# A change to a kernel

A Trainium2 kernel in Tile. Each change is traced through the code before it is run; then its result is given, and at the end why.

## The inputs

From the reference program:

~~~python
D_MODEL = 2048
BATCH = 1
SEQ = 256
DEPTH = 1
EPS = 1e-6
ROPE_THETA = 10000.0
Q_BLOCK = 128
MLA_HEADS = 8
MLA_Q_RANK = 768
MLA_KV_RANK = 512
MLA_NOPE = 128
MLA_ROPE = 64
MLA_V = 128
MLA_QK = MLA_NOPE + MLA_ROPE
DIFF_HEADS = 8
DIFF_HD = 64
DIFF_VD = 2 * DIFF_HD
PEER_HEADS = 8
PEER_NKEYS = 128
PEER_EXPERTS = PEER_NKEYS * PEER_NKEYS
PEER_QDIM = 256
PEER_HALF = PEER_QDIM // 2
PEER_TOPK = 16
PEER_CHUNK = 128
OFF_CQ = 0
OFF_CKV = OFF_CQ + MLA_Q_RANK
OFF_KR = OFF_CKV + MLA_KV_RANK
OFF_DQ = OFF_KR + MLA_ROPE
OFF_DK = OFF_DQ + DIFF_HEADS * 2 * DIFF_HD
OFF_DV = OFF_DK + DIFF_HEADS * 2 * DIFF_HD
OFF_GATE = OFF_DV + DIFF_HEADS * DIFF_VD
IN_COLS = OFF_GATE + 2 * D_MODEL
DEPTH_2 = 2
RET_HEADS = 4
RET_HEAD_DIM = D_MODEL // 2 // RET_HEADS
RET_WIDTH = RET_HEADS * RET_HEAD_DIM
CONV_WIDTH = D_MODEL - RET_WIDTH
CONV_K = 3
RET_CHUNK = 128
EVEN_IN = 4 * RET_WIDTH + 4 * CONV_WIDTH
ATTN_HEAD_DIM = 64
ATTN_Q_HEADS = D_MODEL // ATTN_HEAD_DIM
WINDOW = 128
def setup_inputs(seed=0):
    out = dict(first_inputs(seed))
    for name, value in second_inputs(seed + 1).items():
        if name != "x":
            out[name + "_2"] = value
    return out
def setup_inputs(seed=0):
    import zlib
    import numpy as np
    out = dict(_drawn_inputs(seed))
    spreads = {}
    factors = {'b_gate': 4.206,
     'g_cq': 5.305,
     'g_ckv': 3.95,
     'od_norm_w_2': 8.0,
     'od_q_norm_w_2': 8.0,
     'od_k_norm_w_2': 8.0,
     'od_sinks_2': 56.242}
    for name, (base, spread) in spreads.items():
        noise = np.random.default_rng([zlib.crc32(name.encode()), seed]).standard_normal(out[name].shape)
        drawn = base * np.exp(spread * noise) if base else spread * noise
        out[name] = __import__('jax').numpy.asarray(drawn.astype(out[name].dtype))
    for name, factor in factors.items():
        out[name] = (out[name] * factor).astype(out[name].dtype)
    return out
~~~

## The kernel

This version passes the check below. Parts that the changes do not touch are left out, as marked.

~~~python
import math
from collections import deque
from contextlib import ExitStack
import numpy as np
import concourse.bacc as bacc
import concourse.bass as bass
import concourse.tile as tile
from concourse import mybir
from concourse.bass_utils import run_bass_kernel_spmd
from concourse.masks import make_identity
F32 = mybir.dt.float32
F32R = mybir.dt.float32r
F16 = mybir.dt.float16
U32 = mybir.dt.uint32
AF = mybir.ActivationFunctionType
ALU = mybir.AluOpType
AX = mybir.AxisListType
PSUM = bass.MemoryType.PSUM
P = 128
T = 256
D = 2048
EPS = 1e-6
NEG = -1e30
LAMBDA_INIT = 0.8 - 0.6 * math.exp(-0.3 * 0)
GSCALE = 2.0 ** 15
GAINS = [("g_norm1", 16), ("g_cq", 6), ("g_ckv", 4), ("g_norm2", 16), ("g_final", 16),
         ("ev_norm", 16), ("od_norm", 16), ("g_subln", 1)]
GOFF = {}
_o = 0
for _n, _k in GAINS:
    GOFF[_n] = _o
    _o += _k
NGAIN = _o
LOOK = 3
GT = 8
class Builder:
    def __init__(self, tc, d, ctx):
        self.tc, self.nc, self.d, self.ctx = tc, tc.nc, d, ctx
        pool = lambda name, bufs, **kw: ctx.enter_context(tc.tile_pool(name=name, bufs=bufs, **kw))
        self.cst = pool("cst", 1)
        self.sl = pool("sl", 1)
        self.rawp = pool("rawp", 4)
        self.hip = pool("hip", 4)
        self.lop = pool("lop", 4)
        self.evp = pool("evp", 6)
        self.smp = pool("smp", 4)
        self.accp = pool("accp", 4, space=PSUM)
        self.trp = pool("trp", 2, space=PSUM)
        self.sdp = pool("sdp", 2, space=PSUM)
        self.queue = deque()
        self.tasks = []
        self.credit = 0.0
        self.now = 0
        self.seq = 0
        self.plan = []
        self.ready = {}
        self.nprep = 0
        self.ncons = 0
    def slot(self, tag, shape, dt=F32, name=None):
        return self.sl.tile(shape, dt, tag=tag, name=name or tag)
    def pair(self, tag, dt, name):
        t = self.slot(tag, [P, 32, T], dt, name=name)
        return t[:, 0:16], t[:, 16:32]
    def ev(self, shape=(P, 512), dt=F32):
        return self.evp.tile(list(shape), dt, tag="ev", name="ev")
    def at(self, shape=(P, 512), dt=F32):
        return self.atp.tile(list(shape), dt, tag="at", name="at")
    def acc(self):
        return self.accp.tile([P, 512], F32, tag="acc", name="acc")
    def tr(self):
        return self.trp.tile([P, 512], F32, tag="tr", name="tr")
    def sd(self):
        return self.sdp.tile([P, 512], F32, tag="sd", name="sd")
    def small(self, n, tag, dt=F32, bufs=None):
        return self.smp.tile([P, n], dt, tag=tag, name=tag, **({"bufs": bufs} if bufs else {}))
    def add_plan(self, w):
        nb, kc, _, kk, n = w.shape
        step = 2 if n <= 512 else 1
        for b in range(nb):
            for c in range(kc):
                for k0 in range(0, kk, step):
                    self.plan.append((w[b, c][:, k0:min(kk, k0 + step)], min(step, kk - k0), n))
    def prep(self, upto):
        nc = self.nc
        while self.nprep < min(upto, len(self.plan)):
            src, ks, n = self.plan[self.nprep]
            raw = self.rawp.tile([P, ks, n], F32, tag="raw", name="raw")
            nc.sync.dma_start(raw, src)
            hi = self.hip.tile([P, ks, n], F32R, tag="hi", name="hi")
            lo = self.lop.tile([P, ks, n], F32R, tag="lo", name="lo")
            nc.scalar.activation(hi, raw, AF.Copy)
            nc.vector.tensor_tensor(lo, raw, hi.bitcast(F32), op=ALU.subtract)
            self.ready[self.nprep] = [(hi[:, k], lo[:, k]) for k in range(ks)]
            self.nprep += 1
    def next_part(self):
        self.prep(self.ncons + 1 + LOOK)
        parts = self.ready.pop(self.ncons)
        self.ncons += 1
        return parts
    def spawn(self, gen, label=""):
        if gen is None:
            return
        self.seq += 1
        self.advance([gen, 0, self.seq, label, True], new=True)
    def later(self, fn, label=""):
        self.seq += 1
        self.queue.append((fn, self.seq, label))
    def advance(self, task, new=False):
        try:
            wait = next(task[0])
            task[1] = self.now + (wait or 1)
            if new:
                self.tasks.append(task)
        except StopIteration:
            if not new:
                self.tasks.remove(task)
    def tick(self, rate=0.0):
        self.now += 1
        for task in list(self.tasks):
            if task[1] <= self.now:
                self.advance(task)
        self.credit = min(self.credit + rate, 2.0)
        while self.credit >= 1.0 and self.queue:
            fn, seq, label = self.queue[0]
            if any(t[2] < seq and t[4] for t in self.tasks):
                break
            self.credit -= 1.0
            self.queue.popleft()
            self.advance([fn(), 0, seq, label, False], new=True)
    def settle(self):
        while any(t[4] for t in self.tasks):
            self.tick()
    def flush(self, label=None):
        busy = lambda: (any(label is None or t[3] == label for t in self.tasks)
                        or any(label is None or l == label for _, _, l in self.queue))
        while busy():
            self.tick(1.0)
    def dense(self, w, lhs, evac, rate=0.5):
        nc = self.nc
        nb, kc, _, kk, n = w.shape
        for b in range(nb):
            accs = [self.acc() for _ in range(2)]
            k = 0
            while k < kc * kk:
                if b == 0 and k >= (kc - 1) * kk:
                    self.settle()
                for wh, wl in self.next_part():
                    for t in range(2):
                        xh, xl = lhs(k, t)
                        o = accs[t][:, :n]
                        nc.tensor.matmul(o, xh, wh, start=(k == 0), stop=False)
                        nc.tensor.matmul(o, xh, wl, start=False, stop=False)
                        nc.tensor.matmul(o, xl, wh, start=False, stop=(k == kc * kk - 1))
                    k += 1
                self.tick(rate)
            for t in range(2):
                self.spawn(evac(b, t, accs[t][:, :n]))
    def rsqrt(self, out, ss, n, div, mul=None):
        nc = self.nc
        v = self.small(n, "rs_v")
        y = self.small(n, "rs_y")
        q = self.small(n, "rs_q")
        nc.vector.tensor_scalar(v, ss, 1.0 / div, EPS, op0=ALU.mult, op1=ALU.add)
        nc.gpsimd.tensor_tensor(y, v, self.mhalf[:, :n], op=ALU.pow)
        nc.vector.tensor_tensor(q, y, y, op=ALU.mult)
        nc.vector.tensor_tensor(q, q, v, op=ALU.mult)
        nc.vector.tensor_scalar(q, q, -0.5, 1.5, op0=ALU.mult, op1=ALU.add)
        if mul is None:
            nc.vector.tensor_tensor(out, y, q, op=ALU.mult)
        else:
            nc.vector.scalar_tensor_tensor(out, y, mul, q, op0=ALU.mult, op1=ALU.mult)
    def transpose4(self, row, n=4):
        ps = self.tr()
        for j in range(n):
            self.nc.tensor.transpose(ps[:, j * P:(j + 1) * P], row[:, j * P:(j + 1) * P], self.ident)
        return ps.rearrange("p (k t) -> p k t", t=P)[:, :n]
    def split_evac(self, ps, hi, lo, gain=None, scale=1.0, row_gain=None):
        nc = self.nc
        n = ps.shape[1]
        if gain is not None:
            u = self.at([P, n, P])
            nc.vector.tensor_tensor(u, ps, gain.unsqueeze(2).to_broadcast([P, n, P]), op=ALU.mult)
            nc.scalar.activation(hi, u, AF.Copy)
            nc.vector.tensor_tensor(lo, u, hi.bitcast(F32), op=ALU.subtract)
        elif isinstance(scale, float) and scale == 1.0:
            nc.scalar.activation(hi, ps, AF.Copy)
            nc.vector.tensor_tensor(lo, ps, hi.bitcast(F32), op=ALU.subtract)
        else:
            nc.scalar.activation(hi, ps, AF.Copy, scale=scale)
            nc.vector.scalar_tensor_tensor(lo, ps, scale, hi.bitcast(F32), op0=ALU.mult, op1=ALU.subtract)
    def row_to_lhs(self, row, HI, LO, kt, t, n=4, gain=None, scale=1.0):
        ps = self.transpose4(row, n)
        s = slice(t * P, (t + 1) * P)
        self.split_evac(ps, HI[:, kt:kt + n, s], LO[:, kt:kt + n, s],
                        None if gain is None else gain[:, kt:kt + n], scale)
    def rope(self, u, H, half, cos, sin, out):
        nc = self.nc
        w = H * 2 * half
        v = lambda a: a.rearrange("p (h s d) -> p h s d", s=2, d=half)
        m1, m2 = self.at([P, w]), self.at([P, w])
        cb = cos.unsqueeze(1).to_broadcast([P, 2 * H, half])
        sb = sin.unsqueeze(1).to_broadcast([P, 2 * H, half])
        f = lambda a: a.rearrange("p (h d) -> p h d", d=half)
        nc.vector.tensor_tensor(f(m1), f(u), cb, op=ALU.mult)
        nc.vector.tensor_tensor(f(m2), f(u), sb, op=ALU.mult)
        self.rope_combine(m1, m2, half, out)
    def rope_combine(self, m1, m2, half, out):
        nc = self.nc
        v = lambda a: a.rearrange("p (h s d) -> p h s d", s=2, d=half)
        a, b = v(m1), v(m2)
        nc.vector.tensor_tensor(out[:, :, 0], a[:, :, 0], b[:, :, 1], op=ALU.subtract)
        nc.vector.tensor_tensor(out[:, :, 1], a[:, :, 1], b[:, :, 0], op=ALU.add)
    def softmax_bank(self, ps, nh, W, mask, scale, sink=None):
        nc = self.nc
        s = self.at([P, nh, W])
        pv = ps.rearrange("p (h w) -> p h w", w=W)
        if isinstance(scale, float):
            nc.vector.scalar_tensor_tensor(s, pv, scale, mask.unsqueeze(1).to_broadcast([P, nh, W]),
                                           op0=ALU.mult, op1=ALU.add)
        else:
            for h in range(nh):
                nc.vector.scalar_tensor_tensor(s[:, h], pv[:, h], scale[h], mask, op0=ALU.mult, op1=ALU.add)
        nm = self.small(nh, "sm_nm")
        sm = self.small(nh, "sm_s")
        if sink is None:
            nc.vector.tensor_reduce(nm, s, axis=AX.X, op=ALU.max, negate=True)
        else:
            mx = self.small(nh, "sm_mx")
            nc.vector.tensor_reduce(mx, s, axis=AX.X, op=ALU.max)
            nc.vector.tensor_tensor(mx, mx, sink, op=ALU.max)
            nc.vector.tensor_scalar(nm, mx, -1.0, None, op0=ALU.mult)
        for h in range(nh):
            nc.scalar.activation(s[:, h], s[:, h], AF.Exp, bias=nm[:, h:h + 1], accum_out=sm[:, h:h + 1])
        if sink is not None:
            es = self.small(nh, "sm_es")
            nc.vector.tensor_tensor(es, sink, nm, op=ALU.add)
            nc.scalar.activation(es, es, AF.Exp)
            nc.vector.tensor_tensor(sm, sm, es, op=ALU.add)
        rr = self.small(nh, "sm_r")
        nc.vector.reciprocal(rr, sm)
        return s, rr
    def p_transposed(self, p, n=4):
        flat = p.rearrange("p h w -> p (h w)")
        ps = self.tr()
        for j in range(n):
            self.nc.tensor.transpose(ps[:, j * P:(j + 1) * P], flat[:, j * P:(j + 1) * P], self.ident)
        pT = self.at([P, n, P])
        self.nc.scalar.activation(pT, ps.rearrange("p (k t) -> p k t", t=P)[:, :n], AF.Copy)
        return pT
    def load(self, tile_, src):
        self.nc.gpsimd.dma_start(tile_, src)
    def cload(self, name, shape, dt=F32, pool=None):
        t = (pool or self.cst).tile(shape, dt, tag=name, name=name)
        self.load(t, self.d[name])
        return t
    def bload(self, name, n, pool=None):
        t = (pool or self.cst).tile([P, n], F32, tag=name, name=name)
        self.load(t, self.d[name].to_broadcast([P, n]))
        return t
    def build(self):
# ... lines 261 to 276 left out
        self.mhalf = cst.tile([P, 8], F32, tag="mhalf", name="mhalf")
        nc.gpsimd.memset(self.mhalf, -0.5)
        self.ident = cst.tile([P, P], F32, tag="ident", name="ident")
        make_identity(nc, self.ident)
        wz = cst.tile([P, 512], F16, tag="wz", name="wz")
# ... lines 282 to 289 left out
    def stat_sum(self, ss4, tag):
        out = self.cst.tile([P, 2], F32, tag=tag + "_ss", name=tag + "_ss")
        self.nc.vector.tensor_reduce(out, ss4, axis=AX.X, op=ALU.add)
        return out
    def block1(self):
        nc, d, cst = self.nc, self.d, self.cst
        ph = ExitStack()
        ppool = ph.enter_context(self.tc.tile_pool(name="ph1", bufs=1))
        self.atp = ph.enter_context(self.tc.tile_pool(name="at1", bufs=8))
        gains = cst.tile([P, NGAIN], F32, tag="gains", name="gains")
        nc.sync.dma_start(gains, d["gains"])
        G = lambda n: gains[:, GOFF[n]:GOFF[n] + dict(GAINS)[n]]
# ... lines 302 to 315 left out
        ss1 = cst.tile([P, 2], F32, tag="ss1", name="ss1")
# ... lines 317 to 321 left out
        r1 = cst.tile([P, 2], F32, tag="r1", name="r1")
# ... lines 323 to 329 left out
        lq = ppool.tile([P, 4, 64], F32, tag="lq", name="lq")
        self.load(lq.rearrange("p a b -> p (a b)"), d["lambda_qk"].to_broadcast([P, 256]))
        lp = ppool.tile([P, 2, 64], F32, tag="lp", name="lp")
        lqv = lq.rearrange("p (a b) c -> p a b c", b=2)
        nc.vector.tensor_tensor(lp, lqv[:, :, 0], lqv[:, :, 1], op=ALU.mult)
        ls = ppool.tile([P, 2], F32, tag="ls", name="ls")
        nc.vector.tensor_reduce(ls, lp, axis=AX.X, op=ALU.add)
        nc.scalar.activation(ls, ls, AF.Exp)
        nlam = ppool.tile([P, 1], F32, tag="nlam", name="nlam")
# ... lines 339 to 343 left out
        cgain = cst.tile([P, 10], F32, tag="cgain", name="cgain")
        nc.vector.tensor_copy(cgain[:, 0:4], G("g_ckv"))
        nc.vector.tensor_copy(cgain[:, 4:10], G("g_cq"))
        ssl = cst.tile([P, 2, 3], F32, tag="ssl", name="ssl")
        rkv = cst.tile([P, 2], F32, tag="rkv", name="rkv")
        rq = cst.tile([P, 2], F32, tag="rq", name="rq")
# ... lines 350 to 353 left out
        def ev_lat(b, t, ps):
            row = self.ev()
            nc.scalar.activation(row, ps, AF.Copy, scale=r1[:, t:t + 1])
            j = self.ev()
            nc.scalar.activation(j, row, AF.Square, accum_out=ssl[:, t, b:b + 1])
            yield 2
            self.row_to_lhs(row, clh, cll, 4 * b, t, 4, cgain)
# ... lines 361 to 377 left out
        sq = cst.tile([P, 2], F32, tag="sq", name="sq")
        nc.vector.tensor_tensor(sq, ssl[:, :, 1], ssl[:, :, 2], op=ALU.add)
        self.rsqrt(rq, sq, 2, 768)
        def to_T(row, dst, n, t):
            tp = self.transpose4(row, n)
            nc.vector.tensor_copy(dst[:, :, t * P:(t + 1) * P], tp)
        def ev_ukv(b, t, ps):
            if b < 2:
                row = self.ev()
                nc.scalar.activation(row, ps, AF.Copy, scale=rkv[:, t:t + 1])
                yield 2
                to_T(row, knT[:, 4 * b:4 * b + 4], 4, t)
            else:
                nc.scalar.activation(vM[:, t, (b - 2) * 512:(b - 1) * 512], ps, AF.Copy, scale=rkv[:, t:t + 1])
        def ev_uq(b, t, ps):
            row = self.ev()
            nc.scalar.activation(row, ps, AF.Copy, scale=rq[:, t:t + 1])
            if b < 2:
                yield 2
                to_T(row, qnT[:, 4 * b:4 * b + 4], 4, t)
            else:
                rr = self.ev()
                self.rope(row, 8, 32, cos64[:, t], sin64[:, t],
                          rr.rearrange("p (h s d) -> p h s d", h=8, s=2))
                yield 2
                to_T(rr, qrT, 4, t)
# ... lines 404 to 407 left out
        def mla_unit(t, h0, nh):
            W = P * (t + 1)
# ... lines 410 to 437 left out
        dv = ppool.tile([P, 2, 1024], F32, tag="dv", name="dv")
        def ev_dqkv(b, t, ps):
            if b < 4:
                row = self.ev()
                nc.scalar.activation(row, ps, AF.Copy, scale=r1[:, t:t + 1])
                rr = self.ev()
                self.rope(row, 8, 32, cos64[:, t], sin64[:, t],
                          rr.rearrange("p (h s d) -> p h s d", h=8, s=2))
                yield 2
                to_T(rr, dqk[:, 4 * b:4 * b + 4], 4, t)
            else:
                nc.scalar.activation(dv[:, t, (b - 4) * 512:(b - 3) * 512], ps, AF.Copy, scale=r1[:, t:t + 1])
# ... lines 450 to 454 left out
        def diff_unit(t, h0, nh, first, last):
            W = P * (t + 1)
# ... lines 457 to 505 left out
        def ev_gate(b, t, ps):
            if t == 0:
                bg = ppool.tile([P, 512], F32, tag="bg", name="bg")
                self.load(bg, d["b_gate"][:, b * 512:(b + 1) * 512].to_broadcast([P, 512]))
                bgs[0] = bg
            dst = (ga if b < 4 else gb)[:, t, (b % 4) * 512:(b % 4 + 1) * 512]
            nc.vector.scalar_tensor_tensor(dst, ps, r1[:, t:t + 1], bgs[0], op0=ALU.mult, op1=ALU.add)
            nc.scalar.activation(dst, dst, AF.Tanh, scale=0.5)
# ... lines 514 to 522 left out
            def ev_a(_, t, ps, sl=sl):
                nc.vector.scalar_tensor_tensor(ga[:, t, sl], ga[:, t, sl], 1.0, ps, op0=ALU.add, op1=ALU.mult)
            def ev_b(_, t, ps, sl=sl, b=b):
                nc.vector.scalar_tensor_tensor(gb[:, t, sl], gb[:, t, sl], 1.0, ps, op0=ALU.add, op1=ALU.mult)
                nc.vector.tensor_tensor(ga[:, t, sl], ga[:, t, sl], gb[:, t, sl], op=ALU.add)
                yield 2
                self.row_to_lhs(ga[:, t, sl], mTh, mTl, 4 * b, t, 4, scale=0.5)
# ... lines 530 to 532 left out
        ss2 = cst.tile([P, 2, 4], F32, tag="ss2", name="ss2")
        def ev_out(b, t, ps):
            sl = slice(b * 512, (b + 1) * 512)
            nc.vector.tensor_tensor(xres[:, t, sl], ps, xres[:, t, sl], op=ALU.add)
            j = self.ev()
            nc.scalar.activation(j, xres[:, t, sl], AF.Square, accum_out=ss2[:, t, b:b + 1])
            yield 2
            self.row_to_lhs(xres[:, t, sl], h2h, h2l, 4 * b, t, 4, G("g_norm2"))
# ... lines 541 to 544 left out
        self.r2 = cst.tile([P, 2], F32, tag="r2", name="r2")
        self.rsqrt(self.r2, s2, 2, D)
        ph.close()
    def peer(self):
        nc, d, cst = self.nc, self.d, self.cst
        ph = ExitStack()
        pp = ph.enter_context(self.tc.tile_pool(name="ph2", bufs=1))
        self.atp = ph.enter_context(self.tc.tile_pool(name="at2", bufs=5))
        r2 = self.r2
        sk = self.cload("skT", [P, 2, P], pool=pp)
        io = pp.tile([P, P], F32, tag="io", name="io")
        nc.gpsimd.iota(io, [[1, P]], base=0, channel_multiplier=0, allow_small_or_imprecise_dtypes=True)
        io16 = pp.tile([P, P, GT], F16, tag="io16", name="io16")
        nc.vector.tensor_copy(io16, io.unsqueeze(2).to_broadcast([P, P, GT]))
        rowT = pp.tile([P, T], F16, tag="rowT", name="rowT")
        colT = pp.tile([P, T], F16, tag="colT", name="colT")
        g1 = pp.tile([P, T], F16, tag="g1", name="g1")
        g2 = pp.tile([P, T], F16, tag="g2", name="g2")
# ... lines 563 to 565 left out
        V = scr2[:, 16:20].rearrange("p a b -> p (a b)").rearrange("p (t h w s) -> p t h w s", t=2, h=8, w=2)
        I = scr2[:, 20:24].rearrange("p a b -> p (a b)").rearrange("p (t h w s) -> p t h w s", t=2, h=8, w=2).bitcast(U32)
        def top16(vals, v, ix, tmp):
            nc.vector.max(v[:, 0:8], vals)
            nc.vector.max_index(ix[:, 0:8], v[:, 0:8], vals)
            nc.vector.match_replace(tmp, v[:, 0:8], vals, -3.0e38)
            nc.vector.max(v[:, 8:16], tmp)
            nc.vector.max_index(ix[:, 8:16], v[:, 8:16], tmp)
# ... lines 574 to 577 left out
        def route_cand(b, t):
            def go():
                h = 2 * b
                cand = self.at([P, 2, 16, 16])
                nc.vector.tensor_tensor(cand, V[:, t, h:h + 2, 0].unsqueeze(3).to_broadcast([P, 2, 16, 16]),
                                        V[:, t, h:h + 2, 1].unsqueeze(2).to_broadcast([P, 2, 16, 16]), op=ALU.add)
                for i in range(2):
                    tmp = self.at([P, 256])
                    s = slice((h + i) * 16, (h + i + 1) * 16)
                    top16(cand[:, i].rearrange("p a b -> p (a b)"), cs[t][:, s], ci[t][:, s], tmp)
                    yield 1
            return go
        def route_fin1(t):
            def go():
                c = cs[t].rearrange("p (h s) -> p h s", s=16)
                e = scr2[:, 4 + t]
                ev = e.rearrange("p (h s) -> p h s", s=16)
                nc.vector.tensor_tensor(ev, c, c[:, :, 0:1].to_broadcast([P, 8, 16]), op=ALU.subtract)
                nc.scalar.activation(e, e, AF.Exp)
                s8 = self.small(8, "s8")
                nc.vector.tensor_reduce(s8, ev, axis=AX.X, op=ALU.add)
                nc.vector.reciprocal(s8, s8)
                nc.vector.tensor_tensor(ev, ev, s8.unsqueeze(2).to_broadcast([P, 8, 16]), op=ALU.mult)
                yield 1
# ... lines 602 to 627 left out
        def route_T(t):
            def go():
                yield 4
                tp = self.tr().rearrange("p (k t) -> p k t", t=P)
                for k, src in enumerate((scr2[:, 12 + t], scr2[:, 14 + t], scr2[:, 4 + t])):
                    nc.tensor.transpose(tp[:, k], src, self.ident)
                s = slice(t * P, (t + 1) * P)
                nc.vector.tensor_copy(rowT[:, s], tp[:, 0])
                nc.vector.tensor_copy(colT[:, s], tp[:, 1])
                nc.scalar.activation(g1[:, s], tp[:, 2], AF.Copy, scale=GSCALE)
                nc.vector.scalar_tensor_tensor(g2[:, s], tp[:, 2], GSCALE, g1[:, s], op0=ALU.mult, op1=ALU.subtract)
            return go
# ... lines 640 to 666 left out
            def ev_u(b, t, ps):
                row = self.ev()
                nc.scalar.activation(row, ps, AF.Gelu_apprx_tanh, scale=r2[:, t:t + 1])
                yield 2
                tp = self.transpose4(row)
                j0 = 4 * b
                dst = Aq[q][:, j0:j0 + 4, t * P:(t + 1) * P]
                if t == 0:
                    nc.vector.tensor_copy(dst, tp)
                else:
                    nc.scalar.activation(dst, tp, AF.Copy)
            self.dense(d["w_u"][q * 8:(q + 1) * 8], self.h2, ev_u, rate=0.25 if q == 0 else 0.55)
        def g_unit(q, t0):
            NT = GT
            def go():
                ts_ = slice(t0, t0 + NT)
                C = pp.tile([P, 32, NT], F16, tag="C", name="C", bufs=2)
                C12 = pp.tile([P, 2, 32, NT], F16, tag="C12", name="C12", bufs=2)
                R = pp.tile([P, P, NT], F16, tag="R", name="R", bufs=2)
# ... lines 686 to 701 left out
        def v_phase(q, rate, after=None):
            w = d["w_v"][q]
            for dh in range(2):
                accs = [[self.acc() for _ in range(2)] for _ in range(2)]
                for c in range(16):
                    a = Aq[q].rearrange("p j t -> p (j t)")[:, c * 512:(c + 1) * 512]
                    for j in range(2):
                        ah = pp.tile([P, T], F32R, tag="ah", name="ah", bufs=3)
                        al = pp.tile([P, T], F32R, tag="al", name="al", bufs=3)
# ... lines 711 to 730 left out
        def queue_g(q):
            for t0 in range(0, T, GT):
                self.later(g_unit(q, t0), f"g{q}")
        ss3 = cst.tile([P, 2, 4], F32, tag="ss3", name="ss3")
        fgain = cst.tile([P, 16], F32, tag="fgain", name="fgain")
        nc.vector.tensor_tensor(fgain, self.G("g_final"), self.G("ev_norm"), op=ALU.mult)
        self.h3 = {}
        def after_v(b, t):
            if "h" not in self.h3:
                self.h3["h"], self.h3["l"] = self.pair("B", F32R, "h3")
            sl = slice(b * 512, (b + 1) * 512)
            j = self.ev()
            nc.scalar.activation(j, xres[:, t, sl], AF.Square, accum_out=ss3[:, t, b:b + 1])
            yield 2
            self.row_to_lhs(xres[:, t, sl], self.h3["h"], self.h3["l"], 4 * b, t, 4, fgain)
# ... lines 746 to 757 left out
        self.r3 = cst.tile([P, 2], F32, tag="r3", name="r3")
        self.rsqrt(self.r3, s3, 2, D)
        ph.close()
    def even(self):
        nc, d, cst = self.nc, self.d, self.cst
        ph = ExitStack()
        pp = ph.enter_context(self.tc.tile_pool(name="ph3", bufs=1))
        self.atp = ph.enter_context(self.tc.tile_pool(name="at3", bufs=5))
# ... lines 766 to 770 left out
        ssy = cst.tile([P, 2], F32, tag="ssy", name="ssy")
# ... lines 772 to 774 left out
        ry = cst.tile([P, 2], F32, tag="ry", name="ry")
        rr = cst.tile([P, 2], F32, tag="rr", name="rr")
        rh = cst.tile([P, 2], F32, tag="rh", name="rh")
        self.rsqrt(ry, ssy, 2, D)
        nc.vector.tensor_tensor(rr, ry, self.r3, op=ALU.mult)
        nc.vector.tensor_scalar(rh, rr, 0.5, None, op0=ALU.mult)
        cos = self.cload("cos256", [P, 2, P], pool=pp)
        sin = self.cload("sin256", [P, 2, P], pool=pp)
        decT = self.cload("decT", [P, 4, P], pool=pp)
        qdec = self.cload("qdec", [P, 4, P], pool=pp)
        kdec = self.cload("kdec", [P, 4], pool=pp)
        cw = self.cload("convw", [P, 8, 3], pool=pp)
        qkv = self.slot("G", [P, 32, T], name="qkv")
        qT, kT = qkv[:, 0:8], qkv[:, 8:16]
        vs = qkv[:, 16:32].rearrange("p (a b) t -> p a (b t)", a=4)
        vr, sg = vs[:, 0:2], vs[:, 2:4]
        kd = pp.tile([P, 1024], F32, tag="kd", name="kd")
        zT = pp.tile([P, 4, T + 2], F32, tag="zT", name="zT")
        nc.vector.memset(zT[:, :, 0:2], 0.0)
        eTh, eTl = self.pair("A", F32R, "eT")
        hold = {}
        def silu2(ps, t):
            th = self.ev()
            nc.scalar.activation(th, ps, AF.Tanh, scale=rh[:, t:t + 1])
            nc.vector.tensor_scalar(th, th, 1.0, None, op0=ALU.add)
            return th
        def ret_unit(t, pr):
            q = slice(t * P, (t + 1) * P)
            def go():
                ps = self.sd()
                for i in range(2):
                    for dh in range(2):
                        k = (2 * pr + i) * 2 + dh
                        nc.tensor.matmul(ps[:, i * P:(i + 1) * P], kT[:, k, q], qT[:, k, q],
                                         start=(dh == 0), stop=(dh == 1))
                sT = self.at([P, 2, P])
                nc.vector.tensor_tensor(sT, ps[:, :2 * P].rearrange("p (h i) -> p h i", i=P),
                                        decT[:, 2 * pr:2 * pr + 2], op=ALU.mult)
                prevs = []
                yield 1
                if t == 1:
                    qd = self.at([P, 2, 2, P])
                    nc.vector.tensor_tensor(qd, qT[:, 4 * pr:4 * pr + 4, q].rearrange("p (h a) t -> p h a t", a=2),
                                            qdec[:, 2 * pr:2 * pr + 2].unsqueeze(2).to_broadcast([P, 2, 2, P]), op=ALU.mult)
                    for i in range(2):
                        h = 2 * pr + i
                        pk = self.sd()
                        for dh in range(2):
                            c = h * 256 + dh * P
                            nc.tensor.matmul(pk[:, dh * 256:(dh + 1) * 256], kd[:, c:c + P], vr[:, 0, h * 256:(h + 1) * 256],
                                             start=True, stop=True)
                        pv = self.at([P, 2, 256])
                        nc.scalar.activation(pv, pk.rearrange("p (a e) -> p a e", a=2), AF.Copy)
                        prevs.append(pv)
                    yield 1
                po = self.sd()
                for i in range(2):
                    h = 2 * pr + i
                    o = po[:, i * 256:(i + 1) * 256]
                    nc.tensor.matmul(o, sT[:, i], vr[:, t, h * 256:(h + 1) * 256], start=True, stop=(t == 0))
                    if t == 1:
                        for dh in range(2):
                            nc.tensor.matmul(o, qd[:, i, dh], prevs[i][:, dh], start=False, stop=(dh == 1))
                ss = self.small(2, "ret_ss")
                j = self.at()
                for i in range(2):
                    nc.scalar.activation(j[:, :256], po[:, i * 256:(i + 1) * 256], AF.Square, accum_out=ss[:, i:i + 1])
                rt = self.small(2, "ret_r")
                self.rsqrt(rt, ss, 2, 256, mul=0.5)
                row = self.ev()
                for i in range(2):
                    c = slice((2 * pr + i) * 256, (2 * pr + i + 1) * 256)
                    nc.vector.scalar_tensor_tensor(row[:, i * 256:(i + 1) * 256], po[:, i * 256:(i + 1) * 256], rt[:, i:i + 1],
                                                   sg[:, t, c], op0=ALU.mult, op1=ALU.mult)
                yield 4
                self.row_to_lhs(row, eTh, eTl, 4 * pr, t, 4)
            return go
        def ev_in(b, t, ps):
            r = rr[:, t:t + 1]
            s = slice(t * P, (t + 1) * P)
            if b < 4:
                row = self.ev()
                nc.scalar.activation(row, ps, AF.Copy, scale=r)
                ro = self.ev()
                self.rope(row, 2, P, cos[:, t], sin[:, t], ro.rearrange("p (h s d) -> p h s d", h=2, s=2))
                if b >= 2 and t == 0:
                    for i in range(2):
                        h = 2 * (b - 2) + i
                        nc.vector.tensor_scalar(kd[:, h * 256:(h + 1) * 256], ro[:, i * 256:(i + 1) * 256],
                                                kdec[:, h:h + 1], None, op0=ALU.mult)
                yield 2
                tp = self.transpose4(ro)
                nc.vector.tensor_copy((qT if b < 2 else kT)[:, 4 * (b % 2):4 * (b % 2) + 4, s], tp)
            elif b < 6:
                nc.scalar.activation(vr[:, t, (b - 4) * 512:(b - 3) * 512], ps, AF.Copy, scale=r)
            elif b < 8:
                th = silu2(ps, t)
                nc.vector.scalar_tensor_tensor(sg[:, t, (b - 6) * 512:(b - 5) * 512], ps, r, th, op0=ALU.mult, op1=ALU.mult)
                if b == 7 and t == 1:
                    for tt in range(2):
                        for pr in range(2):
                            self.later(ret_unit(tt, pr))
            else:
                half, kind = (b - 8) // 4, (b - 8) % 4
                if kind == 0:
                    u = self.ev()
                    nc.scalar.activation(u, ps, AF.Copy, scale=r)
                    hold["u", t] = u
                elif kind == 1:
                    u = hold.pop(("u", t))
                    nc.vector.scalar_tensor_tensor(u, ps, r, u, op0=ALU.mult, op1=ALU.mult)
                    yield 2
                    tp = self.transpose4(u)
                    nc.vector.tensor_copy(zT[:, :, 2 + t * P:2 + (t + 1) * P], tp)
                    c = pp.tile([P, 4, P], F32, tag="cv", name="cv", bufs=2)
                    for k in range(4):
                        w = lambda i: cw[:, 4 * half + k, i:i + 1]
                        z = lambda i: zT[:, k, t * P + i:t * P + i + P]
                        nc.vector.tensor_scalar(c[:, k], z(0), w(0), None, op0=ALU.mult)
                        nc.vector.scalar_tensor_tensor(c[:, k], z(1), w(1), c[:, k], op0=ALU.mult, op1=ALU.add)
                        nc.vector.scalar_tensor_tensor(c[:, k], z(2), w(2), c[:, k], op0=ALU.mult, op1=ALU.add)
                    hold["c", t] = c
                elif kind == 2:
                    g = self.ev()
                    nc.scalar.activation(g, ps, AF.Copy, scale=r)
                    hold["g", t] = g
                else:
                    th = silu2(ps, t)
                    g = hold.pop(("g", t))
                    nc.vector.tensor_tensor(th, th, g, op=ALU.mult)
                    nc.vector.scalar_tensor_tensor(g, ps, r, th, op0=ALU.mult, op1=ALU.mult)
                    yield 2
                    tp = self.transpose4(g)
                    c = hold.pop(("c", t))
                    nc.vector.scalar_tensor_tensor(c, tp, 0.5, c, op0=ALU.mult, op1=ALU.mult)
                    k0 = 8 + 4 * half
                    nc.scalar.activation(eTh[:, k0:k0 + 4, s], c, AF.Copy)
                    nc.vector.tensor_tensor(eTl[:, k0:k0 + 4, s], c, eTh[:, k0:k0 + 4, s].bitcast(F32), op=ALU.subtract)
        h3 = lambda k, t: (h3h[:, k, t * P:(t + 1) * P], h3l[:, k, t * P:(t + 1) * P])
        self.dense(d["ev_in"], h3, ev_in, rate=0.1)
        self.flush()
        h4h, h4l = self.pair("B", F32R, "h4")
        ss4 = cst.tile([P, 2, 4], F32, tag="ss4", name="ss4")
        def ev_out(b, t, ps):
            sl = slice(b * 512, (b + 1) * 512)
            nc.vector.tensor_tensor(xres[:, t, sl], ps, xres[:, t, sl], op=ALU.add)
            j = self.ev()
            nc.scalar.activation(j, xres[:, t, sl], AF.Square, accum_out=ss4[:, t, b:b + 1])
            yield 2
            self.row_to_lhs(xres[:, t, sl], h4h, h4l, 4 * b, t, 4, self.G("od_norm"))
        eT = lambda k, t: (eTh[:, k, t * P:(t + 1) * P], eTl[:, k, t * P:(t + 1) * P])
        self.dense(d["ev_out"], eT, ev_out)
        self.h4 = lambda k, t: (h4h[:, k, t * P:(t + 1) * P], h4l[:, k, t * P:(t + 1) * P])
        s4 = self.stat_sum(ss4, "r4")
        self.r4 = cst.tile([P, 2], F32, tag="r4", name="r4")
        self.rsqrt(self.r4, s4, 2, D)
        ph.close()
    def odd(self):
        nc, d, cst = self.nc, self.d, self.cst
        ph = ExitStack()
        pp = ph.enter_context(self.tc.tile_pool(name="ph4", bufs=1))
        self.atp = ph.enter_context(self.tc.tile_pool(name="at4", bufs=9))
        xres, r4 = self.xres, self.r4
        rh = cst.tile([P, 2], F32, tag="rh4", name="rh4")
        nc.vector.tensor_scalar(rh, r4, 0.5, None, op0=ALU.mult)
        sinks = self.bload("sinks", 32, pool=pp)
        tabs = {}
        for n in ("q", "k"):
            w = self.bload(n + "_norm", 64, pool=pp)
            tb = pp.tile([P, 2, 2, 2, 32], F32, tag=n + "tab", name=n + "tab")
            wv = w.rearrange("p (s d) -> p s d", s=2)
            for t in range(2):
                for i, src in enumerate((self.cos64, self.sin64)):
                    nc.vector.tensor_tensor(tb[:, t, i], wv, src[:, t].unsqueeze(1).to_broadcast([P, 2, 32]), op=ALU.mult)
            tabs[n] = tb
        qo = self.slot("G", [P, 32, T], name="qo")
        qT = qo[:, 0:16]
        orow = qo[:, 16:32].rearrange("p (t b) c -> p t (b c)", t=2)
        kT = pp.tile([P, 4, T], F32, tag="kTo", name="kTo")
        vo = pp.tile([P, 2, 256], F32, tag="vo", name="vo")
        masks = self.masks
        maskO = {0: masks[:, 1], 1: masks[:, 2:4].rearrange("p a b -> p (a b)")}
        qrs = pp.tile([P, 2, 32], F32, tag="qrs", name="qrs")
        def norm_rope(row, H, tab, t, out, rs=None):
            w = H * 64
            j = self.at([P, H, 64])
            rv = row[:, :w].rearrange("p (h d) -> p h d", d=64)
            nc.scalar.activation(j, rv, AF.Square)
            ss = self.small(8, "o_ss")
            nc.vector.tensor_reduce(ss[:, :H], j, axis=AX.X, op=ALU.add)
            if rs is None:
                rk = self.small(8, "o_rs")
                self.rsqrt(rk[:, :H], ss[:, :H], H, 64)
                nc.vector.tensor_tensor(rv, rv, rk[:, :H].unsqueeze(2).to_broadcast([P, H, 64]), op=ALU.mult)
            m1, m2 = self.at([P, w]), self.at([P, w])
            for m, i in ((m1, 0), (m2, 1)):
                nc.vector.tensor_tensor(m.rearrange("p (h d) -> p h d", d=64), rv,
                                        tab[:, t, i].rearrange("p s d -> p (s d)").unsqueeze(1).to_broadcast([P, H, 64]), op=ALU.mult)
            self.rope_combine(m1, m2, 32, out)
            if rs is not None:
                self.rsqrt(rs, ss[:, :H], H, 64, mul=64.0 ** -0.5)
        def att_unit(g, t, h0, nh):
            W = P * (t + 1)
            q = slice(t * P, (t + 1) * P)
            def go():
                ps = self.sd()
                for i in range(nh):
                    h = h0 + 2 * i
                    hf = slice((h % 2) * 64, (h % 2) * 64 + 64)
                    nc.tensor.matmul(ps[:, i * W:(i + 1) * W], qT[hf, h // 2, q], kT[hf, g, :W], start=True, stop=True)
                p, rr = self.softmax_bank(ps, nh, W, maskO[t], [qrs[:, t, h0 + 2 * i:h0 + 2 * i + 1] for i in range(nh)],
                                          sinks[:, h0:h0 + 2 * nh - 1:2])
                yield 4
                pT = self.p_transposed(p)
                yield 2
                po = self.sd()
                for i in range(nh):
                    for k in range(t + 1):
                        nc.tensor.matmul(po[:, i * 64:(i + 1) * 64], pT[:, i * (t + 1) + k], vo[:, k, g * 64:(g + 1) * 64],
                                         start=(k == 0), stop=(k == t))
                for i in range(nh):
                    h = h0 + 2 * i
                    nc.scalar.activation(orow[:, t, h * 64:(h + 1) * 64], po[:, i * 64:(i + 1) * 64], AF.Copy,
                                         scale=rr[:, i:i + 1])
            return go
        def ev_in(b, t, ps):
            r = r4[:, t:t + 1]
            s = slice(t * P, (t + 1) * P)
            if b == 0:
                row = self.ev()
                nc.scalar.activation(row[:, :256], ps[:, :256], AF.Copy, scale=r)
                nc.scalar.activation(vo[:, t], ps[:, 256:], AF.Copy, scale=r)
                ro = self.ev()
                rv = ro.rearrange("p (h u d) -> p h u d", h=4, u=2)
                norm_rope(row, 4, tabs["k"], t, rv[:, :, 0].rearrange("p h (s d) -> p h s d", s=2))
                nc.vector.tensor_copy(rv[:, :, 1], rv[:, :, 0])
                yield 6 + t
                tp = self.transpose4(ro)
                nc.vector.tensor_copy(kT[:, :, s], tp)
            elif b < 5:
                row = self.ev()
                nc.scalar.activation(row, ps, AF.Copy, scale=r)
                ro = self.ev()
                g = b - 1
                norm_rope(row, 8, tabs["q"], t, ro.rearrange("p (h s d) -> p h s d", h=8, s=2), qrs[:, t, 8 * g:8 * g + 8])
                nh = 4 if t == 0 else 2
                for h0 in range(8 * g, 8 * g + 8, 2 * nh):
                    self.later(att_unit(g, t, h0, nh), f"o{g}")
                    self.later(att_unit(g, t, h0 + 1, nh), f"o{g}")
                yield 4 + t
                tp = self.transpose4(ro)
                nc.vector.tensor_copy(qT[:, 4 * g:4 * g + 4, s], tp)
            else:
                if t == 0:
                    self.flush(f"o{b - 5}")
                c = slice((b - 5) * 512, (b - 4) * 512)
                th = self.ev()
                nc.scalar.activation(th, ps, AF.Tanh, scale=rh[:, t:t + 1])
                w = self.ev()
                nc.vector.scalar_tensor_tensor(w, ps, r, orow[:, t, c], op0=ALU.mult, op1=ALU.mult)
                nc.vector.scalar_tensor_tensor(w, th, 1.0, w, op0=ALU.add, op1=ALU.mult)
                yield 2
                self.row_to_lhs(w, oh, ol, 4 * (b - 5), t, 4, scale=0.5)
        oh, ol = self.pair("A", F32R, "oo")
        self.dense(d["od_in"], self.h4, ev_in, rate=0.5)
        self.flush()
        def ev_out(b, t, ps):
            sl = slice(b * 512, (b + 1) * 512)
            o = self.ev()
            nc.vector.tensor_tensor(o, ps, xres[:, t, sl], op=ALU.add)
            nc.sync.dma_start(d["out_0_dram"][t * P:(t + 1) * P, sl], o)
        oT = lambda k, t: (oh[:, k, t * P:(t + 1) * P], ol[:, k, t * P:(t + 1) * P])
        self.dense(d["od_out"], oT, ev_out)
        ph.close()
PEER_ORDER = [("u", 0), ("u", 1), ("v", 0), ("u", 2), ("v", 1), ("u", 3), ("v", 2), ("v", 3)]
def pack(w, n=512, kk=4):
    k, m = w.shape
    kc = k // (P * kk)
    return np.ascontiguousarray(w.reshape(kc, kk, P, m // n, n).transpose(3, 0, 2, 1, 4))
def chan(a):
    return np.ascontiguousarray(a.reshape(-1, P).T)
def consts():
    f = np.float32
    out = {}
    pos = np.arange(T, dtype=f)
    for d, key in ((64, "64"), (256, "256")):
        inv = (f(10000.0) ** (-np.arange(0, d, 2, dtype=f) / f(d))).astype(f)
        ang = (pos[:, None] * inv[None, :]).astype(f)
        lay = lambda a: np.ascontiguousarray(a.astype(f).reshape(2, P, d // 2).transpose(1, 0, 2))
        out["cos" + key] = lay(np.cos(ang))
        out["sin" + key] = lay(np.sin(ang))
    i = np.arange(P)
    causal = np.where(i[None, :] <= i[:, None], f(0), f(NEG))
    band = np.where(i[None, :] > i[:, None], f(0), f(NEG))
    out["masks"] = np.ascontiguousarray(np.stack([np.zeros((P, P), f), causal, band, causal], 1).astype(f))
    lg = np.log(1.0 - 2.0 ** (-5.0 - np.arange(4)))
    diff = (i[None, :] - i[:, None]).astype(np.float64)
    dec = np.where(diff[:, None, :] >= 0, np.exp(lg[None, :, None] * np.maximum(diff[:, None, :], 0)), 0.0)
    out["decT"] = np.ascontiguousarray((dec / 16.0).astype(f))
    out["qdec"] = np.ascontiguousarray(np.broadcast_to(np.exp(lg[:, None] * (i[None, :] + 1.0)), (P, 4, P)).astype(f))
    out["kdec"] = np.ascontiguousarray((np.exp(lg[None, :] * (127.0 - i[:, None])) / 16.0).astype(f))
    return out
def arrange(a):
    a = {k: np.asarray(v) for k, v in a.items()}
    x = a["x"][0]
    o = {}
    o["xT"] = np.ascontiguousarray(x.T.reshape(16, P, T).transpose(1, 0, 2))
    o["x"] = np.ascontiguousarray(x.reshape(2, P, D).transpose(1, 0, 2))
    o["gains"] = np.concatenate([chan(a["g_norm1"][0]), chan(a["g_cq"][0]), chan(a["g_ckv"][0]), chan(a["g_norm2"][0]),
                                 chan(a["g_final"]), chan(a["ev_norm_w_2"][0]), chan(a["od_norm_w_2"][0]),
                                 chan(a["g_subln"][0])], axis=1)
    w = a["w_in"][0]
    cq, ckv, kr, rest = 768, 512, 64, 1344
    o["w_ckvq"] = pack(np.concatenate([w[:, cq:cq + ckv], w[:, :512]], 1))
    o["w_kr"] = pack(np.concatenate([w[:, 512:768], w[:, 1280:1344]], 1), n=320)
    o["w_dqkv"] = pack(w[:, rest:rest + 3072])
    o["w_gate"] = pack(w[:, rest + 3072:])
    uq = a["w_uq"][0].reshape(768, 8, 192)
    o["w_uq"] = pack(np.concatenate([uq[:, :, :128].reshape(768, 1024), uq[:, :, 128:].reshape(768, 512)], 1), kk=3)
    ukv = a["w_ukv"][0].reshape(512, 8, 256)
    o["w_ukv"] = pack(np.concatenate([ukv[:, :, :128].reshape(512, 1024), ukv[:, :, 128:].reshape(512, 1024)], 1))
    o["w_oa"] = pack(a["w_o_mla"][0])
    o["w_ob"] = pack(a["w_o_diff"][0])
    o["w_out1"] = pack(a["w_out"][0])
    o["w_qp"] = pack(a["w_q_peer"][0])
    o["skT"] = np.ascontiguousarray(a["sub_keys"][0].transpose(2, 0, 1))
    u = a["expert_u"][0].reshape(P, 32, 4, 4, 4, P)
    o["w_u"] = np.ascontiguousarray(u.transpose(1, 3, 5, 4, 2, 0)).reshape(32, 4, P, 4, 512)
    v = a["expert_v"][0].reshape(P, 4, 16, 2, 2, 1024)
    o["w_v"] = np.ascontiguousarray(v.transpose(1, 4, 2, 0, 3, 5))
    e = a["ev_w_in_2"][0]
    cols = [np.arange(i * 1024, (i + 1) * 1024) for i in (0, 1, 2, 3)]
    for h in range(2):
        for i in (6, 5, 4, 7):
            cols.append(np.arange(i * 1024 + h * 512, i * 1024 + (h + 1) * 512))
    o["ev_in"] = pack(e[:, np.concatenate(cols)])
    o["ev_out"] = pack(a["ev_w_out_2"][0])
    o["convw"] = np.ascontiguousarray(a["ev_conv_w_2"][0].reshape(3, 8, P).transpose(2, 1, 0))
    e = a["od_w_in_2"][0]
    o["od_in"] = pack(np.concatenate([e[:, 2048:2560], e[:, :2048], e[:, 2560:]], 1))
    o["od_out"] = pack(a["od_w_out_2"][0])
    o["b_gate"] = a["b_gate"][0][None]
    o["lambda_qk"] = a["lambda_qk"][0].reshape(1, 256)
    o["g_final"] = a["g_final"][None]
    o["q_norm"] = a["od_q_norm_w_2"]
    o["k_norm"] = a["od_k_norm_w_2"]
    o["sinks"] = a["od_sinks_2"]
    o.update(consts())
    return {k: np.ascontiguousarray(v) for k, v in o.items()}
def build(ins):
    nc = bacc.Bacc("TRN2", target_bir_lowering=False, num_devices=1)
    d = {n: nc.dram_tensor(n, v.shape, mybir.dt.from_np(v.dtype), kind="ExternalInput").ap() for n, v in ins.items()}
    d["out_0_dram"] = nc.dram_tensor("out_0_dram", [T, D], F32, kind="ExternalOutput").ap()
    with tile.TileContext(nc) as tc, ExitStack() as ctx:
        Builder(tc, d, ctx).build()
    return nc
def kernel(**inputs):
    ins = arrange(inputs)
    nc = build(ins)
    r = run_bass_kernel_spmd(nc, [ins], core_ids=[0])
    return np.asarray(r.results[0]["out_0_dram"]).reshape(1, T, D)
~~~

## The check

Each version is built for the chip and then run in the instruction-level simulator with its race detector on. The run must end, and the outputs must be finite and agree with the reference within bounds. A version can fail by a data race, a semaphore race, a deadlock, NaN or inf, wrong values, a read of memory that it has not written, or a refusal by the build. The simulator fills memory that was never written with NaN and refuses most reads of bytes that still belong to an earlier tile. Tile gives a tile its slot at its first write; tiles of one tag take their slots in the order in which the code first writes them, while other ready work may be reordered; a deadlock over slots is found when the kernel is built.

## Change 1, to the kernel above

~~~diff
--- before.py
+++ after.py
@@ -44,9 +44,9 @@
         self.lop = pool("lop", 4)
         self.evp = pool("evp", 6)
         self.smp = pool("smp", 4)
-        self.accp = pool("accp", 4, space=PSUM)
+        self.accp = pool("accp", 3, space=PSUM)
         self.trp = pool("trp", 2, space=PSUM)
-        self.sdp = pool("sdp", 2, space=PSUM)
+        self.sdp = pool("sdp", 3, space=PSUM)
         self.queue = deque()
         self.tasks = []
         self.credit = 0.0
~~~

### Trace

1. The diff has one hunk, in `Builder.__init__`. `accp` goes from 4 buffers to 3, affecting PSUM tag `acc`, used by `acc()`. `sdp` goes from 2 buffers to 3, affecting PSUM tag `sd`, used by `sd()`. `trp` stays at 2. No shape, index, SBUF pool, or explicit semaphore line changes.

2. Does the PSUM total still fit? Each tile is `[P, 512], F32`, so 512 x 4 = 2048 bytes per partition. The Trainium skill's page on PSUM gives 8 banks of 2 KiB per partition. Before: 4 + 2 + 2 = 8 banks. After: 3 + 2 + 3 = 8 banks. The space is exactly used in both, so no refusal for space arises.

3. Does a third `sd` slot harm anything? `ret_unit` at t = 1 takes one `sd` tile for scores, then one `pk` per head (i = 0, 1), then `po`. Each `pk` is copied out by `nc.scalar.activation(pv, ...)` right after its matmuls. `att_unit` takes `ps` and then `po`. One more slot only loosens these waits, and each tile has its own bank. Tile draws the release waits itself, so this half closes clean.

4. Does `dense` live with three `acc` slots? Each b makes `accs = [self.acc() for _ in range(2)]`, first written at k = 0 with `start=(k == 0)`. At b = 0 the tiles take slots 0 and 1. At b = 1 the first takes slot 2, and the second waits for the release of b = 0's t = 0 tile. That release depends only on the evacuation spawned after b = 0's last k. The printed evacuations read `ps` before their first `yield`: `ev_lat` copies it to `row`, `ev_in` of `even` reads it in `silu2` and the following `scalar_tensor_tensor`.
At b = 2 the two tiles wait for both tiles of b = 0 or 1, whose readers precede them in the code. No read of `ps` lies behind a later block's matmul. The cost is less overlap; there is no cycle.

5. What about `odd`'s `self.flush(f"o{b - 5}")` at t = 0, which comes before the Tanh reads `ps`? The two accumulators of block b are then held, while the flushed `att_unit` code uses `sd` and `tr` only. `acc` is not requested there, so the evacuation is reached.

6. How many `acc` tiles does `v_phase` hold at once? The line is `accs = [[self.acc() for _ in range(2)] for _ in range(2)]`, placed before `for c in range(16):`, so four tiles are live for each dh. The host layout in `arrange` gives `w_v` the shape [4, 2, 16, 128, 2, 1024]: per (q, dh) there are 16 x 2 = 32 parts, each `n` = 1024 wide. An output of 256 tokens by 1024 columns is 2 x 2 tiles of 128 x 512, hence exactly four banks.
The matmul lines 711 to 730 are left out; the printed allocation and shapes show that the four quadrants are all summed across the c loop.

7. Run it by hand with 3 slots. At c = 0, j = 0, part 0 is hi/lo [P, 1, 1024], and `ah`/`al` hold both token halves. The first three accumulators take slots 0, 1, 2. The fourth's first matmul needs a slot, and the earliest release is that of accumulator one. That release follows its evacuation, which needs its last matmul at c = 15, j = 1, reading part 31.

8. Could the scheduler put the fourth accumulator's work off until then? Its matmul at part 0 still has to read that part's `hi`, and the matching `ah`. `hip` has 4 slots and `ah` has `bufs=3`, with one fresh `ah` per (c, j). With part 0's readers unfinished, its slots are not released; likewise parts 1, 2, 3. The fourth `ah` (c = 1, j = 1) and part 4's `hi` then have no slot. Accumulator one stops at about part 2 of 32, never reaches part 31, and never releases. The cycle is closed: accumulator four waits for accumulator one, which waits for operands held by accumulator four. Reordering does not open it.

9. Could an earlier phase fail first? `block1` and the first `u_phase` calls use `dense` with two accumulators, as in step 4; `g_unit` and parts of `build` are not printed. With 4 buffers the same `v_phase` fits exactly: 4 tiles, 4 slots.

10. Weighing: the larger `sd` pool and the bank total are harmless. The four simultaneous accumulators on three slots form a slot cycle, certain on every schedule. The forecast is a deadlock over slots, found while the kernel is built, in the first `v_phase`.

Verdict before the run: it deadlocks (chance of passing: 3 in 100).

### Result

The version deadlocked.

~~~text
DeadlockException: Deadlock detected!
Tile ah_9750 (needed by I-9752, InstActivation from kernel.py::712) is waiting for a slot of tag 'ah' (without tag= or offset=, a tile's tag is its name) of pool 'ph2' (bufs=3); all of that tag's slots are held by ah_9670, ah_9706, ah_9728.
Tile hi_9712 (needed by I-9714, InstActivation from kernel.py::91) is waiting for a slot of tag 'hi' (without tag= or offset=, a tile's tag is its name) of pool 'hip' (bufs=4); all of that tag's slots are held by hi_9598, hi_9616, hi_9634, hi_9676.
Tile acc_9669 (needed by I-9688, InstMatmult from kernel.py::719) is waiting for a slot of tag 'acc' (without tag= or offset=, a tile's tag is its name) of pool 'accp' (bufs=3); all of that tag's slots are held by acc_9666, acc_9667, acc_9668.
Tile raw_9824 (needed by I-9825, InstDMACopy from kernel.py::88) is waiting for a slot of tag 'raw' (without tag= or offset=, a tile's tag is its name) of pool 'rawp' (bufs=4); all of that tag's slots are held by raw_9710, raw_9732, raw_9754, raw_9802.
Tile at_14793 (needed by I-14794, InstActivation from kernel.py::696) is waiting for a slot of tag 'at' (without tag= or offset=, a tile's tag is its name) of pool 'at2' (bufs=5); all of that tag's slots are held by at_13142, at_13155, at_14607, at_14663, at_14725.
Tile sd_14934 (needed by I-14935, InstMatmult from kernel.py::694) is waiting for a slot of tag 'sd' (without tag= or offset=, a tile's tag is its name) of pool 'sdp' (bufs=3); all of that tag's slots are held by sd_14784, sd_14840, sd_14878.
Tile R_14973 (needed by I-14977, InstTensorTensor from kernel.py::690) is waiting for a slot of tag 'R' (without tag= or offset=, a tile's tag is its name) of pool 'ph2' (bufs=2); all of that tag's slots are held by R_14855, R_14911.
[cut]
~~~

## Trying a fix

Steps 6 to 8 found this fault: `acc_9669` is the fourth accumulator, and `acc_9666` to `acc_9668` hold all three slots. The repair can supply a fourth bank during `v_phase`; drawing it from `sd` keeps both changed pool sizes and leaves two `sd` slots for other work.

~~~diff
--- before.py
+++ after.py
@@ -703,5 +703,5 @@
             w = d["w_v"][q]
             for dh in range(2):
-                accs = [[self.acc() for _ in range(2)] for _ in range(2)]
+                accs = [[self.acc(), self.acc()], [self.acc(), self.sd()]]
                 for c in range(16):
                     a = Aq[q].rearrange("p j t -> p (j t)")[:, c * 512:(c + 1) * 512]
~~~

The four accumulators now occupy three `acc` banks and one `sd` bank of the same shape and dtype, and the total stays at eight banks. Beside the long-lived `sd` tile, two slots remain, as many as the passing kernel had. The risk lies in the left-out evacuation and `g_unit` lines, should they keep `sd` tiles live across the boundary between two `dh` passes. The message shows earlier phases got past three `acc` slots, so a pass is likely. Chance of passing: 88 in 100.

The patched version passed the check.

The run confirms the cause: with one `sd` tile as the fourth accumulator, the build ends and the check passes; the patched version was not run on a chip. The patch cures the fault and keeps both new pool sizes. It gives up part of the change's gain: during `v_phase` that accumulator takes one `sd` bank, the number the change added. The forecast's risk over left-out `g_unit` and evacuation lines did not show.

## Why change 1 failed

The rule is that tiles that are live together need a slot each, and that a slot comes free only after the last use of the tile in it. It comes from how Tile hands out the slots of a tag. Before the change, `accp` had four buffers for the four entries of `accs` in `v_phase`, so the whole list could stay open through the loop over `c`.

On a chip. The build stops while the instructions are being ordered, so no program exists and nothing reaches a chip.

The trace in hindsight. Steps 6 to 8 decided it, and the message confirms the `acc`, `ah` and `hi` waits.

Step 8's "Accumulator one stops at about part 2 of 32" agrees with the message, since each (c, j) pass takes one part and one `ah`, so three `ah` slots serve parts 0 to 2; the part at which it stops is not printed.

Step 4's "At b = 2 the two tiles wait for both tiles of b = 0 or 1" is loose: by its own count of slots, they wait for the second tile of b = 0 and the first of b = 1. Its conclusion for `dense` stands, as the patched version passed with `accp` still at 3.

The account of the matmuls rested on left-out lines, as step 6 said. The `sd` pool's third slot did not prevent the stall; in the patched version three `sd` slots pass, with one of them lent to `v_phase`.

To carry over. When a change shrinks a pool's `bufs`, count for every user of the tag the tiles that are live together, not only in the common routine: an accumulator list whose entries are all written in every pass of a long loop needs one slot per entry until each entry's last use, unless the operands of the passes can stay in their own slots while an entry waits.
